# A change to a kernel

A Trainium2 kernel in Tile. Each change is traced through the code before it is run; then its result is given, and at the end why.

## The inputs

From the reference program:

~~~python
D_MODEL = 1024
BATCH = 1
SEQ = 2048
DEPTH = 2
N_MIXERS = 2
N_GLA = (DEPTH + 1) // N_MIXERS
N_RWKV = DEPTH // N_MIXERS
GLA_HEADS = 4
GLA_KEY_WIDTH = D_MODEL // 2
GLA_VAL_WIDTH = D_MODEL
GLA_DK = GLA_KEY_WIDTH // GLA_HEADS
GLA_DV = GLA_VAL_WIDTH // GLA_HEADS
GLA_GATE_RANK = 16
GLA_GATE_NORMALIZER = 16.0
GLA_CHUNK = 64
GLA_IN = 2 * GLA_KEY_WIDTH + 2 * GLA_VAL_WIDTH + GLA_GATE_RANK
RWKV_HEAD = 64
RWKV_WIDTH = D_MODEL
RWKV_HEADS = RWKV_WIDTH // RWKV_HEAD
RWKV_DECAY_RANK = 64
RWKV_ICLR_RANK = 64
RWKV_IN = 4 * RWKV_WIDTH + RWKV_DECAY_RANK + RWKV_ICLR_RANK
RMS_EPS = 1e-6
GN_EPS = 64e-5
kernel_name = "hybrid_gla_rwkv7_interleaved"
_first_inputs = setup_inputs
_narrow_inputs = setup_inputs
~~~

The reference program's inputs, by name, type and shape:

~~~text
x: float32 [1, 2048, 1024]
gla_pre_norm: float32 [1, 1024]
gla_w_in: float32 [1, 1024, 3088]
gla_w_alpha_up: float32 [1, 16, 512]
gla_b_alpha: float32 [1, 512]
gla_head_norm: float32 [1, 256]
gla_w_out: float32 [1, 1024, 1024]
gla_post_norm: float32 [1, 1024]
rwkv_pre_norm: float32 [1, 1024]
rwkv_w_in: float32 [1, 1024, 4224]
rwkv_mu: float32 [1, 4224]
rwkv_w0: float32 [1, 1024]
rwkv_w_decay_up: float32 [1, 64, 1024]
rwkv_a0: float32 [1, 1024]
rwkv_w_iclr_up: float32 [1, 64, 1024]
rwkv_k_k: float32 [1, 1024]
rwkv_k_a: float32 [1, 1024]
rwkv_r_k: float32 [1, 16, 64]
rwkv_ln_w: float32 [1, 1024]
rwkv_ln_b: float32 [1, 1024]
rwkv_w_out: float32 [1, 1024, 1024]
rwkv_post_norm: float32 [1, 1024]
~~~

## The kernel

This version passes the check below. Parts that the changes do not touch are left out, as marked.

~~~python
import heapq
import math
from contextlib import ExitStack
from types import SimpleNamespace
import concourse.bass as bass
import concourse.tile as tile
from concourse import mybir
from concourse._compat import with_exitstack
F32 = mybir.dt.float32
F32R = mybir.dt.float32r
AF = mybir.ActivationFunctionType
ALU = mybir.AluOpType
PSUM = bass.MemoryType.PSUM
DRAM = bass.MemoryType.DRAM
P = 128
T = 2048
# ... lines 17 to 19 left out
NH = T // HALF
TB = 512
NTB = HALF // TB
C = 64
NC_ = TB // C
GH, GDK, GDV = 4, 128, 256
SC = 128
NS = TB // SC
# ... lines 28 to 32 left out
        "gla_post_norm", "rwkv_pre_norm", "rwkv_w_in", "rwkv_mu", "rwkv_w0", "rwkv_w_decay_up", "rwkv_a0",
        "rwkv_w_iclr_up", "rwkv_k_k", "rwkv_k_a", "rwkv_r_k", "rwkv_ln_w", "rwkv_ln_b", "rwkv_w_out",
        "rwkv_post_norm"]
_OUTS = [((1, T, D), "float32")]
def _places(*groups):
    res = {}
    for name, p in groups:
        res.update((f"{name}{j}", q) for j, q in enumerate(p)) if isinstance(p, tuple) else res.update({name: p})
    return res
class Trunk:
    def __init__(self, ctx, tc, ins, out):
        self.tc, self.nc, self.i, self.out = tc, tc.nc, ins, out
        self.sb = ctx.enter_context(tc.tile_pool(name="sb", bufs=1))
        self.pp = ctx.enter_context(tc.tile_pool(name="pp", bufs=1, space=PSUM))
        self.dr = ctx.enter_context(tc.tile_pool(name="dr", bufs=1, space=DRAM))
        self.n = 0
        self.last = {}
        self.clock, self.events = None, []
# ... lines 51 to 57 stand in the diff
        return self.sb.tile([P, *shape], dt, tag=tag, name=f"{tag}_{self.n}", bufs=self.BUFS[tag])
    def const(self, name, shape, dt=F32):
        return self.sb.tile(shape, dt, tag=name, name=name, bufs=1)
    def ps(self, tag, shape):
        self.n += 1
        return self.pp.tile(shape, F32, tag=tag, name=f"ps_{tag}_{self.n}", bufs=self.PB[tag])
    def put(self, name, fn, base=None):
        if self.clock is None:
            fn()
            return
        self.n += 1
        t = (self.clock if base is None else base) + self.PLACE[name]
        heapq.heappush(self.events, (t, self.n, fn))
    def run(self, until):
        while self.events and self.events[0][0] < until:
            self.clock, _, fn = heapq.heappop(self.events)
            fn()
        self.clock = until
    def mm(self, out, lhsT, rhs, start=True, stop=True):
        return self.nc.tensor.matmul(out, lhsT, rhs, start=start, stop=stop)
    def order(self, key, ins):
        prev = self.last.get(key)
        if prev is not None:
            self.tc.add_manual_dep(ins.ins, prev.ins.name,
                                   mybir.DependencyInfo(mybir.DependencyClass.NoSync, mybir.DependencyReason.DATA),
                                   reason="accumulation groups of one bank")
        self.last[key] = ins
    def mm3(self, out, lh, ll, rh, rl, nk, lsel, rsel, key=None, first=True, last=True):
        n = 3 * nk
        j = 0
        for k in range(nk):
            for a, b in ((lh, rh), (lh, rl), (ll, rh)):
                ins = self.mm(out, lsel(a, k), rsel(b, k), start=first and j == 0, stop=last and j == n - 1)
                if key is not None:
                    self.order(key, ins)
                j += 1
    def blocksum(self, out, hi, lo):
        self.mm(out, self.bo, hi, stop=False)
        self.mm(out, self.bo, lo, start=False)
    def split(self, src, hi, lo, quick=False):
        g = self.nc.gpsimd
        if not quick:
            g.tensor_scalar(hi, src, 1.0, 0.0, op0=ALU.mult, op1=ALU.add)
# ... lines 101 to 103 left out
        for c in (slice(0, n), slice(n, 2 * n)):
            self.nc.scalar.copy(hi[:, c], src[:, c])
            self.nc.vector.tensor_sub(lo[:, c], src[:, c], hi[:, c].bitcast(F32))
    def wfetch(self, src, a, b, quick=False, more=None, tags=("wh", "wl", None)):
# ... lines 108 to 111 left out
        st = self.t(tags[2] or ("ws", "Ti")[self.raws % 2], 1024)[:, :w]
        V = lambda t: t.rearrange("p (k c) -> p k c", k=a)
        nc.sync.dma_start(V(st)[:, :, 0:b], src.rearrange("(k p) c -> p k c", p=P))
        if more is not None:
            nc.sync.dma_start(V(st)[:, :, b:], more.rearrange("(k p) c -> p k c", p=P))
        def split():
            hi, lo = (self.t(t, 1024, dt=F32R)[:, :w] for t in tags[:2])
            if quick is not None:
                self.split(st, hi, lo, quick)
                return V(hi), V(lo)
            def part(c):
                c = slice(c * w // 3, (c + 1) * w // 3)
                nc.scalar.copy(hi[:, c], st[:, c])
                nc.gpsimd.tensor_sub(lo[:, c], st[:, c], hi[:, c].bitcast(F32))
            return V(hi), V(lo), [lambda c=c: part(c) for c in range(3)]
        return split
    def eighths(self, src, done, then):
# ... lines 129 to 131 left out
        def load(k):
            st = self.t("qs", TB)
            self.nc.sync.dma_start(st, src[k * P:(k + 1) * P, :])
            def high():
                self.nc.scalar.copy(hi[:, k, :], st)
                self.put("part.low", low)
            def low():
                self.nc.vector.tensor_sub(lo[:, k, :], st, hi[:, k, :].bitcast(F32))
                then()
            self.put("part.high", high)
        return [lambda k=k: load(k) for k in range(NK)]
    def setup(self, ahead=True):
        nc, i = self.nc, self.i
        g = nc.gpsimd
        if ahead:
            staged = [self.t("A", D) for _ in range(4)]
            gb = [self.t("bv", TB) for _ in range(2)]
# ... lines 149 to 153 left out
        ident = self.ident = self.const("ident", [P, P])
        g.memset(ident, 0.0)
        g.affine_select(out=ident, in_=ident, compare_op=ALU.not_equal, fill=1.0, base=0, pattern=[[-1, P]],
                        channel_multiplier=1)
        cc = self.cc = self.const("cc", [P, 6])
        for j, v in enumerate((1.0, 15 * math.log(2.0), GN_EPS, -0.5)):
            g.memset(cc[:, j:j + 1], v)
        self.one, self.c15, self.geps, self.nhalf = (cc[:, j:j + 1] for j in range(4))
# ... lines 162 to 165 left out
        self.ys = [[self.dr.tile([D, TB], F32, tag=f"ys_{l}_{q}", name=f"ys_{l}_{q}", bufs=1)
                    for q in range(NH * NTB)] for l in range(2)]
    def constants(self):
        nc, g, ident = self.nc, self.nc.gpsimd, self.ident
        mk = self.mask = self.const("mask", [P, P])
# ... lines 171 to 188 left out
        for h in (0, 64):
            g.tensor_scalar(cen[h:h + 64, h:h + 64], ident[h:h + 64, h:h + 64], 1.0, -1.0 / 64, op0=ALU.mult,
                            op1=ALU.add)
# ... lines 192 to 194 left out
        X = mybir.AxisListType.X
        nc.vector.tensor_reduce(m4q, ident.rearrange("p (q r c) -> p q r c", q=4, r=4), axis=X, op=ALU.add)
        nc.vector.tensor_reduce(m4, m4q.rearrange("p q r -> p r q"), axis=X, op=ALU.add)
        nc.vector.tensor_reduce(id32, ident.rearrange("p (q j) -> p j q", q=4), axis=X, op=ALU.add)
        m2 = self.m2 = self.const("m2", [P, 2])
        nc.vector.tensor_reduce(m2, m4.rearrange("p (u h) -> p u h", u=2), axis=X, op=ALU.add)
        mask16 = self.mask16 = self.const("mask16", [P, 32])
        g.memset(mask16[:, 16:32], 0.0)
        nc.vector.tensor_reduce(mask16[:, 0:1], id32[:, 16:32], axis=X, op=ALU.add)
        nc.vector.tensor_copy(mask16[:, 1:16], mask16[:, 0:1].broadcast_to([P, 15]))
# ... lines 205 to 207 left out
        self.Q = [self.t(t, GDV) for t in ("Tl", "TD", "TT", "wt")]
# ... lines 209 to 212 left out
    def params(self):
        nc, i = self.nc, self.i
        rows = self.t("L", 1024)
        vecs = [("mu", i["rwkv_mu"], 33), ("w0", i["rwkv_w0"], 8), ("a0", i["rwkv_a0"], 8), ("kk", i["rwkv_k_k"], 8),
                ("ka", i["rwkv_k_a"], 8), ("rk", i["rwkv_r_k"], 8), ("lw", i["rwkv_ln_w"], 8),
                ("lb", i["rwkv_ln_b"], 8), ("ba", i["gla_b_alpha"], 4), ("gh", i["gla_head_norm"], 2)]
        tot = sum(v[2] for v in vecs)
# ... lines 220 to 226 left out
        tp = self.ps("tp", [P, 512])
        nc.tensor.transpose(tp[:, 0:tot], rows[0:tot, 0:P], self.ident[0:tot, 0:tot])
        prm = self.const("prm", [P, tot])
        nc.vector.tensor_copy(prm, tp[:, 0:tot])
# ... lines 231 to 234 left out
        for dst, src, bias in (("omu", "mu", 1.0), ("nw0", "w0", 0.0), ("na0", "a0", 0.0), ("oka", "ka", 1.0)):
            nc.vector.tensor_scalar(self.v[dst], self.v[src], -1.0, bias, op0=ALU.mult, op1=ALU.add)
    def yrows(self, layer, half, j):
        q, c = divmod(8 * half + j, 4)
        return self.ys[layer][q][:, c * P:(c + 1) * P]
    def rstd(self, ss, n):
        nc = self.nc
        w = ss.shape[1]
        u = self.t("s1", 8)
        nc.vector.tensor_scalar(u[:, 0:w], ss, 1.0 / n, RMS_EPS, op0=ALU.mult, op1=ALU.add)
        r = self.t("s1", 8)
        nc.gpsimd.tensor_tensor(r[:, 0:w], u[:, 0:w], self.nhalf.broadcast_to([P, w]), op=ALU.pow)
        return r[:, 0:w]
    def norms(self, src, gb, done, staged=None):
# ... lines 249 to 253 left out
        if staged is None:
            pair = [self.t("A", D) for _ in range(2)]
        def square(j):
# ... lines 257 to 261 left out
            ss = self.t("s1", 8)
            ins = nc.scalar.activation(lo[:, :, j * P:(j + 1) * P], xt.rearrange("p (k c) -> p k c", k=NK), AF.Square,
                                       accum_out=ss[:, 0:1])
            if staged is None:
                self.order("start", ins)
            xts[j], rs[j] = xt, self.rstd(ss[:, 0:1], D)
        def scale(j):
            for kg in range(2):
                c2 = slice(kg * TB, (kg + 1) * TB)
                nc.vector.scalar_tensor_tensor(xts[j][:, c2], xts[j][:, c2], rs[j], gb[kg], op0=ALU.mult, op1=ALU.mult)
        def turn(j, kg):
            cols = slice(j * P, (j + 1) * P)
            tp = self.ps("tp", [P, 4, P])
            for k in range(4):
                nc.tensor.transpose(tp[:, k, :], xts[j][:, (kg * 4 + k) * P:(kg * 4 + k + 1) * P], self.ident)
            o = hi[:, kg * 4:kg * 4 + 4, cols]
            res = nc.scalar.copy(o, tp)
            nc.vector.tensor_sub(lo[:, kg * 4:kg * 4 + 4, cols], tp, o.bitcast(F32))
            return res
        return square, scale, turn
    def prenorm(self, src, gb, done):
        square, scale, turn = self.norms(src, gb, done)
        square(0)
        scale(0)
        for j in range(4):
            if j < 3:
                square(j + 1)
                scale(j + 1)
            for kg in range(2):
                yield self.PRE[0] + self.PRE[1] * (2 * j + kg)
                turn(j, kg)
    def acc(self, py, y, W):
        for k in range(NK):
            if k % 2 == 0:
                yield
            for m, (a, b) in enumerate(((0, 0), (0, 1), (1, 0))):
                self.mm(py, y[a][:, k, :], W[b][:, k, :], start=k == 0 and m == 0, stop=k == NK - 1 and m == 2)
    def outfirst(self, j, y, W):
        py = self.ps("pj", [P, TB])
        yield from self.acc(py, y, W)
        o = self.t(("kx", "rx")[j % 2], TB)
        self.nc.scalar.copy(o, py)
        self.nc.sync.dma_start(self.raw[j * P:(j + 1) * P, :], o)
    def outproj(self, take, W, g, res, dst, raw=None, g2=None, h2=None):
# ... lines 306 to 311 left out
        for ch, t in enumerate(gb2):
            nc.sync.dma_start(t, g2[0, c2(ch)].partition_broadcast(P))
        def finish(half, j, py, ss):
# ... lines 315 to 332 left out
            for ch in range(2):
                nc.vector.scalar_tensor_tensor(hs[ch], xt[ch], r, gb2[ch], op0=ALU.mult, op1=ALU.mult)
                tp = self.ps("ch", [P, 4, P])
# ... lines 336 to 344 left out
        for grp in groups:
            py = {}
# ... lines 347 to 362 left out
    def layer1out(self, x):
# ... lines 364 to 366 left out
        for ch in range(2):
            rh = self.t("R", NK, TB, dt=F32R)
            rl = self.t("R", NK, TB, dt=F32R)
            for k in range(NK):
                st = self.t(("kx", "rx")[k % 2], TB)
# ... lines 372 to 389 left out
        for _ in proj:
# ... lines 391 to 402 left out
        a(o, o, AF.Exp, scale=-1.0)
# ... lines 404 to 455 left out
    def load_alpha(self, h):
        us = self.t("us", 2, P)
        for r in (0, 16, 32):
            self.nc.sync.dma_start(us[r:r + 16, 0, :], self.i["gla_w_alpha_up"][0, :, h * P:(h + 1) * P])
        up = self.uh[0:48, 0, :]
# ... lines 461 to 463 left out
    def start(self, proj, norms, load, fetched, loaded):
        square, scale, turn = norms
# ... lines 466 to 514 left out
    def gla_proj(self, u, half, h, nxt, tbs, hT, take, ads, res):
# ... lines 516 to 528 left out
        def face(tb):
            tp = self.ps("tp", [P, NS, SC])
# ... lines 531 to 536 left out
            pz = self.ps("tp", [P, TB])
# ... lines 538 to 572 left out
        for tb, o in zip(tbs, res):
            v = o[2] = self.t("A", NS, GDV)
            pv = [self.ps(t, [P, w]) for t in ("ch", "ch", "pj", "pj")]
# ... lines 576 to 597 left out
        for which in self.feats(h, (2, 3, 4, 5)):
            W = take()
            for tb, o in zip(tbs, res):
# ... lines 601 to 607 left out
                else:
                    if u % 2 == 0:
                        if b == 0:
                            sg = self.t("ra", 2, TB)
# ... lines 612 to 617 left out
    def gla_rec(self, half, h, tb, span, q, k, v, sg, f):
        nc = self.nc
        at = lambda p: span[0] + span[1] * p
        Q = self.Q[h]
        yield at(self.REC[0])
        pt = self.ps("tp", [P, NS, SC])
# ... lines 624 to 635 left out
        pa = self.ps("tp", [P, NS, SC])
# ... lines 637 to 645 left out
        def pair(tag, x):
            t = self.t(tag, 2, GDV, dt=F32R)
            nc.scalar.copy(t[:, 0], x)
            (nc.vector if tag == "wa" else nc.gpsimd).tensor_sub(t[:, 1], x, t[:, 0].bitcast(F32))
            return t[:, 0], t[:, 1]
        def three(out, a, b, start, stop, key=None):
            for j, (x, y) in enumerate(((0, 0), (0, 1), (1, 0))):
                ins = self.mm(out, a[x], b[y], start=start and j == 0, stop=stop and j == 2)
                if key is not None:
                    self.order(key, ins)
        Qb = self.t("BK", 2, GDV)
        Qf = self.t("y", 2, GDV)
        Qn = Qb[:, 1, :]
        nc.gpsimd.tensor_scalar(Qn, Q, f[:, 4:5], 0.0, op0=ALU.mult, op1=ALU.add)
        og = [self.t("BK", 2, GDV) for _ in range(2)]
        ss = self.t("s1", 8)
        po = None
        Qhl, vhl = pair("wa", Qn), pair("qs", v[:, 0, :])
        for n in range(NS):
            yield at(self.REC[2] + self.REC[3] * n)
            if n % 2 == 0:
                po = self.ps(("y", "x")[n // 2], [P, 2, GDV])
            key = po.tensor.name
            pS = self.ps("tp", [P, GDV])
            three(pS, (kh[:, n, :], kl[:, n, :]), vhl, True, True)
            ab = [((atth[:, n, :], attl[:, n, :]), vhl), ((qh[:, n, :], ql[:, n, :]), Qhl)]
            for j, (a, b) in enumerate(reversed(ab) if n == 0 else ab):
                three(po[:, n % 2, :], a, b, j == 0, j == 1, key)
            if n < NS - 1:
                vhl = pair(("S", "qs")[n % 2], v[:, n + 1, :])
            nc.gpsimd.tensor_scalar(Qf[:, n % 2, :], Qn, f[:, n:n + 1], 0.0, op0=ALU.mult, op1=ALU.add)
            Qn = Q if n == NS - 1 else Qb[:, n % 2, :]
            nc.vector.scalar_tensor_tensor(Qn, pS, f[:, n:n + 1], Qf[:, n % 2, :], op0=ALU.mult, op1=ALU.add)
# ... lines 679 to 687 left out
        for b in range(2):
            yield at(self.REC[4] + self.REC[5] * b)
            pt = self.ps("tp", [P, NS, SC])
            for n in range(NS):
                nc.tensor.transpose(pt[:, n, :], og[n // 2][:, n % 2, b * P:(b + 1) * P], self.ident)
            oT = self.t(("sq", "BK")[b], TB)
            nc.vector.scalar_tensor_tensor(oT, pt.rearrange("p a b -> p (a b)"), self.v["gh"][:, b:b + 1], sg[b],
# ... lines 695 to 697 left out
    def shifted(self, name, pp, blk, o, then):
# ... lines 699 to 701 left out
        def last():
            nc.vector.scalar_tensor_tensor(o, pp, self.v["omu"][:, blk:blk + 1], ts[:, 0:TB], op0=ALU.mult, op1=ALU.add)
            if then is not None:
                then()
            self.put(name + ".carry", lambda: nc.gpsimd.tensor_scalar(cr, ts[:, TB:TB + 1], 1.0, 0.0, op0=ALU.mult,
                                                                      op1=ALU.add))
        def previous():
            nc.scalar.activation(ts[:, 1:TB + 1], pp, AF.Copy, scale=self.v["mu"][:, blk:blk + 1])
            self.put(name + ".sum", last)
        nc.gpsimd.tensor_scalar(ts[:, 0:1], cr, 1.0, 0.0, op0=ALU.mult, op1=ALU.add)
        self.put(name + ".mu", previous)
    def projw(self, name, hT, W, blk, o, then=None):
        pp = self.ps("pj", [P, TB])
        for k in range(NK):
            if k % 2 == 0:
                yield
            for m, (a, b) in enumerate(((0, 0), (0, 1), (1, 0))):
                self.mm(pp, W[a][:, k, :], hT[b][:, k, :], start=k == 0 and m == 0, stop=k == NK - 1 and m == 2)
        self.shifted(name, pp, blk, o, then)
    def lowrank(self, o, res):
        nc = self.nc
        H = (slice(0, 64), slice(64, 128))
        z = o[0:64, :]
        def tanh1():
            nc.scalar.activation(z, z, AF.Exp, scale=-2.0)
            self.put("tanh2", tanh2)
        def tanh2():
            nc.vector.tensor_scalar(z, z, 1.0, None, op0=ALU.add)
# ... lines 730 to 733 left out
        def tanh4():
            nc.vector.tensor_scalar(z, z, 2.0, -1.0, op0=ALU.mult, op1=ALU.add)
            self.put("high", high)
        def high():
            res.extend(self.t(t, TB, dt=F32R) for t in ("xw", "xa"))
            for h, x in zip(H, res):
                nc.scalar.copy(x[h], o[h])
            self.put("low", low)
        def low():
            for h, x in zip(H, res):
                nc.vector.tensor_sub(o[h], o[h], x[h].bitcast(F32))
            self.put("swap", swap)
        def swap():
            ps = self.ps("tp", [P, TB])
            for h in range(2):
                self.mm(ps[H[1 - h]], self.ident[H[h], H[h]], o[H[h]])
            self.put("face", lambda: face(ps))
        def face(ps):
            nc.scalar.copy(res[0][H[1]], ps[H[1]])
            nc.vector.tensor_copy(res[1][H[0]], ps[H[0]])
        self.put("tanh1", tanh1)
    def load_up(self, hp):
        i = self.i
        us = self.up = self.t("us", 2, P)
        for b, w in enumerate((i["rwkv_w_decay_up"], i["rwkv_w_iclr_up"])):
            for h in (0, 64):
                self.nc.sync.dma_start(us[h:h + 64, b, :], w[0, :, hp * P:(hp + 1) * P])
    def split_up(self, j):
        g, us = self.nc.gpsimd, self.up
        if j == 0:
            g.tensor_scalar(self.uh, us, 1.0, 0.0, op0=ALU.mult, op1=ALU.add)
            return
        for b in range(2):
            q = slice(64 * b, 64 * b + 64)
# ... lines 768 to 770 left out
    EARLY = 2
    SPAN = (0.6, 1, 1)
    END = (12, 12, 12, 12)
    def rwkv(self, g, out):
        nc, i = self.nc, self.i
        w, wo = i["rwkv_w_in"][0], i["rwkv_w_out"][0]
        off = dict(kx=8, rx=0, vx=16, sg=24, wa=32)
        steps = [(half, hp, tb) for half in range(NH) for tb in range(NTB) for hp in range(NHP)]
        N = len(steps)
        hT, W, tiles, parts = [], [], {}, []
        keys, blocks = [], []
        for n in range(-1, N + 1):
            m = n + 1
            if m < N:
                keys += [("wa", m)] * (m % NHP == 0) + [("kx", m), ("rx", m), ("vx", m)]
            if n >= N - 1:
                keys += [("out", j) for j in ((0, 1), (2, 3))[n - N + 1]]
            sg = n if n < self.EARLY else n - 1
            keys += [("sg", sg)] * (n >= 0 and (n == 0 or sg >= self.EARLY or n < self.EARLY))
# ... lines 790 to 798 left out
        def fetch():
            nxt.raw = None
            if blocks:
                src, a, b, quick = (*blocks.pop(0), False)[:4]
                st = self.t("ws", 1024)
                nc.sync.dma_start(st.rearrange("p (k c) -> p k c", k=a), src.rearrange("(k p) c -> p k c", p=P))
                nxt.raw = st, quick
        def split(name):
            if nxt.raw is None:
                return
            st, quick = nxt.raw
            pair = []
            ready.append(pair)
            def high():
                hi, lo = (self.t(t, 1024, dt=F32R) for t in ("wh", "wl"))
                pair.extend(x.rearrange("p (k c) -> p k c", k=NK) for x in (hi, lo))
                if quick:
                    self.split(st, hi, lo, True)
                    fetch()
                else:
                    nc.gpsimd.tensor_scalar(hi, st, 1.0, 0.0, op0=ALU.mult, op1=ALU.add)
                    self.put(name + ".low", lambda: low(hi, lo))
            def low(hi, lo):
                nc.gpsimd.tensor_sub(lo, st, hi.bitcast(F32))
                fetch()
            if quick:
                high()
            else:
                self.put(name + ".high", high)
        def more():
            if parts and len(blocks) < 25:
                self.put("part", parts.pop(0))
        def take(name="out"):
            split(name)
            if parts and len(blocks) >= 25 and len(blocks) % self.EVERY == 0:
                self.put("part", parts.pop(0))
            return ready.pop(0)
        def stream():
            for name, m in keys:
# ... lines 838 to 840 left out
                half, hp, tb = steps[m]
                blk = off[name] + (hp if name != "wa" else 0)
# ... lines 843 to 848 left out
                if name == "sg" and (m == 0 or hp == NHP - 1):
# ... lines 850 to 852 left out
                    else:
                        ch = q - NH * NTB
                        parts.extend(self.eighths(wo[:, ch * TB:(ch + 1) * TB], W, more))
# ... lines 856 to 859 left out
        for m, t in enumerate(self.first):
            k = slice(2 * m, 2 * m + 2)
            nc.scalar.copy(hi[:, k, :], t)
            (nc.gpsimd if m == 3 else nc.vector).tensor_sub(lo[:, k, :], t, hi[:, k, :].bitcast(F32))
        self.S = self.t("S", NHP, C)
        nc.gpsimd.memset(self.S, 0.0)
        self.ul = self.t("ul", 2, P, dt=F32R)
        for b in range(2):
            q = slice(64 - 64 * b, 128 - 64 * b)
            nc.gpsimd.tensor_scalar(self.ul[q, b, :], self.ident[q, :], 0.0, 0.0, op0=ALU.mult, op1=ALU.add)
        self.Ti = self.t("Ti", NC_, 2 * C)
        nc.gpsimd.memset(self.Ti, 0.0)
# ... lines 872 to 878 left out
        for _ in range(4 * 4 + 1):
            next(filler)
        self.clock = 0.0
        with self.tc.manual_schedule(engines={mybir.EngineType.PE, mybir.EngineType.DVE, mybir.EngineType.Activation,
                                              mybir.EngineType.Pool}):
            for n in range(N + 3):
                cnt = (12 if n == self.EARLY else 16) + self.MORE[n % NHP] * (n < N - NHP) if n + 1 < N else self.END[n + 1 - N]
                names = [f"f{c}" for c in range(16) if cnt > 12 or c % 4 != 3] + [f"e{c}" for c in range(cnt - 16)]
                for f in names:
                    self.put(f, lambda: next(filler, None), n)
                if n < N:
                    half, hp, tb = steps[n]
                    nx = steps[n + 1][1] if n + 1 < N else None, steps[n + 2][1] if n + 2 < N else None
                    self.step(n, half, hp, tb, tiles["x", n - hp], nx, tiles)
                self.run(n + 1)
            self.run(N + 9)
        self.clock = None
# ... lines 896 to 911 stand in the diff
        ("inv_t", 1.4268), ("inv_tt", 1.5042), ("inv_tt2", 1.7010), ("k_mul", 0.3125), ("k_rate", 0.2612),
# ... lines 913 to 938 stand in the diff
    PRE = 0.2, 0.1
    def merge(self, *gens):
        act = [[next(g, None), j, g] for j, g in enumerate(gens)]
        while True:
            act = [a for a in act if a[0] is not None]
            if not act:
                return
            a = min(act, key=lambda a: (int(a[0] * self.SLOTS + 1e-6), a[1]))
            a[0] = next(a[2], None)
    def step(self, n, half, hp, tb, wa, nx, tiles):
        nc = self.nc
        act, dve, pool = nc.scalar, nc.vector, nc.gpsimd
        col = lambda name: self.v[name][:, hp:hp + 1]
        V3 = lambda a: a.rearrange("p (c t) -> p c t", c=NC_)
        f1 = lambda a: a.rearrange("p c t -> p (c t)")
        H = (slice(0, 64), slice(64, 128))
        hf = [slice(j * NC_ // 2, (j + 1) * NC_ // 2) for j in range(2)]
        put = lambda name, fn: self.put(name, fn, n)
        T = SimpleNamespace()
        def piece(fn):
            put(fn.__name__, fn)
        def pieces(count):
            return lambda fn: [put(f"{fn.__name__}{j}", lambda j=j: fn(j)) for j in range(count)]
        @piece
        def zero():
            T.s = self.t("s", NC_, C + 1)
            pool.memset(T.s[:, :, 0:1], 0.0)
            T.s1 = T.s[:, :, 1:C + 1]
        @piece
        def pw():
            T.pw = self.ps("tp", [P, TB])
            for u in (self.uh, self.ul):
                self.mm(T.pw, u[:, 0, :], wa[0], start=u is self.uh, stop=u is self.ul)
        @piece
        def s_exp():
            act.activation(T.s1, V3(T.pw), AF.Exp, scale=-1.0, bias=col("nw0"))
        @piece
        def s_ln():
            act.activation(T.s1, T.s1, AF.Ln, bias=self.one)
        @piece
        def s_inv():
            act.activation(T.s1, T.s1, AF.Exp, scale=-1.0)
        @piece
        def scan():
            T.ep = self.t("ce", NC_, C + 1)
            dve.tensor_tensor_scan(f1(T.ep), self.m520, f1(T.s), 0.0, op0=ALU.mult, op1=ALU.add)
        @piece
        def e_minus():
            T.em = V3(f1(T.s)[:, 0:TB])
            act.activation(T.em, T.ep[:, :, 1:C + 1], AF.Exp, scale=KAPPA)
        @piece
        def e_plus():
            act.activation(f1(T.ep), f1(T.ep), AF.Exp, scale=-KAPPA)
        @piece
        def ends():
            T.pc = self.t("cs", 8)
            pool.tensor_scalar(T.pc, T.ep[:, :, C], 1.0, 0.0, op0=ALU.mult, op1=ALU.add)
        @piece
        def pa():
            T.pa = self.ps("tp", [P, TB])
            for u in (self.uh, self.ul):
                self.mm(T.pa, u[:, 1, :], wa[1], start=u is self.uh, stop=u is self.ul)
# ... lines 1001 to 1006 left out
        def a_exp():
            T.a = self.t("a", TB)
            act.activation(T.a, T.pa, AF.Exp, scale=-1.0, bias=col("na0"))
        @piece
        def a_ln():
            act.activation(T.a, T.a, AF.Ln, bias=self.one)
        @piece
        def a_inv():
            act.activation(T.a, T.a, AF.Exp, scale=-1.0)
        @pieces(2)
        def ae(j):
            if j == 0:
                T.ae = [self.t(t, NC_ // 2, C) for t in ("TD", "TT")]
            pool.tensor_tensor(T.ae[j], V3(T.a)[:, hf[j]], T.em[:, hf[j]], op=ALU.mult)
        @piece
        def k_rate():
            pool.tensor_scalar(T.a, T.a, col("ka"), col("oka"), op0=ALU.mult, op1=ALU.add)
# ... lines 1024 to 1028 left out
        def kk():
            T.kk = self.t("kkx", TB)
            pool.tensor_scalar(T.kk, tiles["kx", n], col("kk"), 0.0, op0=ALU.mult, op1=ALU.add)
# ... lines 1032 to 1043 left out
        def pn():
            T.pn = self.ps("tp", [P, TB])
            self.blocksum(T.pn, T.hl[:, 0, :], T.hl[:, 1, :])
        @piece
        def n_ln():
            act.activation(T.sq, T.pn, AF.Ln, scale=2.0 ** 30)
        @piece
        def n_exp():
            act.activation(T.sq, T.sq, AF.Exp, scale=-0.5, bias=self.c15)
# ... lines 1053 to 1056 left out
        def bk_k():
            T.bk = self.t("bk", NC_, 3 * C)
            dve.tensor_mul(T.bk[:, :, C:2 * C], V3(T.k), T.em)
        @piece
        def ra_a():
            T.ra = self.t("ra", NC_, 2 * C)
            dve.tensor_mul(T.ra[:, :, 0:C], V3(T.kk), T.ep[:, :, 0:C])
        @pieces(2)
        def bk_b(j):
            dve.scalar_tensor_tensor(T.bk[:, hf[j], 0:C], V3(T.kk)[:, hf[j]], -1.0, T.ae[j], op0=ALU.mult, op1=ALU.mult)
        @piece
        def bk_copy():
            act.copy(T.bk[64:128, :, 2 * C:], T.bk[64:128, :, 0:C])
            T.lh = T.bk[H[0], :, 0:2 * C], T.bk[H[1], :, C:3 * C]
        @piece
        def ra_r():
            T.r = tiles["rx", n]
            pool.tensor_tensor(T.ra[:, :, C:], V3(T.r), T.ep[:, :, 1:C + 1], op=ALU.mult)
        @pieces(2)
        def pv(j):
            if j == 0:
                T.pv = self.ps("tp", [P, NC_ // 2, 2, C])
                T.v = tiles["vx", n]
            for j in (2 * j, 2 * j + 1):
                self.mm(T.pv[:, j], T.v[:, 2 * j * C:2 * (j + 1) * C], self.cen)
        @pieces(2)
        def ve(cg):
            if cg == 0:
                T.ve = [self.t("ve", 4, 2, C) for _ in range(2)]
            v = T.ve[cg]
            for e in range(2):
                for h in range(2):
                    act.copy(v[H[1 - h], e::2, h, :], T.pv[H[e], 2 * cg:2 * cg + 2, h, :])
# ... lines 1090 to 1092 left out
        @piece
        def r_high():
            T.rh = self.t("kkx", TB, dt=F32R)
            act.copy(T.rh, T.r)
        @piece
        def r_low():
            T.rl = self.t("s", TB, dt=F32R)
            dve.tensor_sub(T.rl, T.r, T.rh.bitcast(F32))
        @piece
        def pb():
            T.pb = self.ps("tp", [P, TB])
            self.blocksum(T.pb, T.rh, T.rl)
        @piece
        def bonus():
            T.bv = self.t("bv", TB)
            dve.tensor_mul(T.bv, T.pb, T.v)
        @pieces(4)
# ... lines 1110 to 1116 stand in the diff
                T.pA[cg] = [self.ps("tp", [P, 4, 2 * C]) for _ in range(2)]
            for c in (2 * j, 2 * j + 1):
                for h in range(2):
                    self.mm(T.pA[cg][h][:, c % 4, :], T.lh[h][:, c, :], T.ra[H[h], c, :])
# ... lines 1121 to 1127 stand in the diff
            if j == 0:
                T.AD = self.t("AD", 16, 2, NC_)
# ... lines 1130 to 1136 stand in the diff
                T.pB = [self.ps("tp", [P, NC_, C]) for _ in range(2)]
            for c in range(4 * j, 4 * j + 4):
                for h in range(2):
                    nc.tensor.transpose(T.pB[h][:, c, :], T.lh[h][:, c, :], self.ident[H[h], H[h]])
        @pieces(2)
        def tokens(h):
            if h == 0:
                T.BK = [self.t("BK", 4, 2, C) for _ in range(2)]
            for cg in range(2):
                act.copy(T.BK[cg][:, :, h, :], T.pB[h][:, cg * 4:cg * 4 + 4, :])
        @piece
        def lanes():
            L = self.t("L", 1024)
            T.L = L[:, 0:512].rearrange("p (t s) -> p t s", t=16)
            T.M = L[:, 512:768].rearrange("p (t s) -> p t s", t=16)
            T.E = L[:, 768:1024].rearrange("p (i m) -> p i m", i=32)
            dve.transpose(T.L, T.AD.rearrange("p t u c -> p (t u) c").unsqueeze(2).broadcast_to([P, 32, 2, NC_]))
        @pieces(2)
        def pick(u):
            if u == 0:
                dve.tensor_scalar(T.M, T.L[:, :, 0:16], self.m2[:, 0:1], None, op0=ALU.mult)
            else:
                dve.scalar_tensor_tensor(T.M, T.L[:, :, 16:32], self.m2[:, 1:2], T.M, op0=ALU.mult, op1=ALU.add)
        @pieces(28)
        def elim(j):
            s = 1 + j // 2
            m = 15 - s
            if j % 2 == 0:
                T.u = self.t("pp", 72)[:, 0:m * s].rearrange("p (t j) -> p t j", t=m)
                dve.tensor_mul(T.u, T.M[:, s + 1:16, s:s + 1].broadcast_to([P, m, s]),
                               T.M[:, s:s + 1, 0:s].broadcast_to([P, m, s]))
# ... lines 1168 to 1170 left out
        def unit_diag():
            pool.memset(T.M.rearrange("p t s -> p (t s)")[:, 0:256:17], 1.0)
        @pieces(4)
        def spread(j):
            half, u = divmod(j, 2)
            o, x, k = T.E[:, 16 * u:16 * u + 16, :], T.M[:, :, 8 * half:8 * half + 8], self.m4[:, 2 * u + half:2 * u + half + 1]
            if half == 0:
                dve.tensor_scalar(o, x, k, None, op0=ALU.mult)
            else:
                dve.scalar_tensor_tensor(o, x, k, o, op0=ALU.mult, op1=ALU.add)
        @piece
        def inv_t():
            T.TD = self.t("TD", NC_, 32)
            dve.transpose(T.TD.rearrange("p c (r m) -> p m r c", r=4), T.E.rearrange("p i m -> p m i"))
        @piece
        def inv_tt():
            T.TT = self.t("TT", NC_, 32)
            dve.transpose(f1(T.TT), f1(T.TD))
        @piece
        def pL():
            T.pL = self.ps("x", [P, NC_, 32])
            for c in range(NC_):
# ... lines 1193 to 1199 stand in the diff
            dve.tensor_mul(T.W, T.pL, self.mask16.unsqueeze(1).broadcast_to([P, NC_, 32]))
        @piece
        def pM():
            T.pM = self.ps("x", [P, NC_, 32])
            for c in range(NC_):
                for q in range(4):
                    q = slice(32 * q, 32 * q + 32)
                    self.mm(T.pM[q, c, :], T.TT[q, c, :], T.W[q, c, :])
        @piece
        def inv_add():
            dve.tensor_add(T.TD, T.pM, T.TD)
        @piece
        def inv_tt2():
            dve.transpose(f1(T.TT), f1(T.TD))
        @piece
        def pW():
            T.pW = self.ps("x", [P, NC_, 32])
# ... lines 1217 to 1223 stand in the diff
                T.wt = self.t("wt", NC_, 32)
            a1 = slice(64 * h + 32, 64 * h + 64)
            act.copy(T.wt[a1], T.pW[a1])
        @pieces(4)
        def Ti(q):
            b = slice(32 * q, 32 * q + 32)
            if q < 2:
                act.copy(self.Ti[b, :, b], T.TD[b])
            else:
                pool.tensor_scalar(self.Ti[b, :, b], T.TD[b], 1.0, 0.0, op0=ALU.mult, op1=ALU.add)
        @piece
        def pT():
            T.pT = self.ps("x", [P, NC_, 32])
            for c in range(NC_):
                for h in range(2):
                    a1 = slice(64 * h + 32, 64 * h + 64)
                    self.mm(T.pT[a1, c, :], T.TT[a1, c, :], T.wt[a1, c, :])
        @pieces(2)
        def Tl(h):
# ... lines 1243 to 1253 stand in the diff
                T.X0 = self.t("sq", 4, 2 * C)
            if j == 2:
# ... lines 1256 to 1262 stand in the diff
            if cg:
                T.pX1 = pX
            else:
                T.pX0 = pX
# ... lines 1267 to 1324 stand in the diff
            act.activation(T.y2, T.y, AF.Square)
        @piece
        def y_high():
            T.yh = self.t("sq", TB, dt=F32R)
            act.activation(T.yh, T.y, AF.Square)
        @piece
        def y_low():
            T.yl = self.t("a", TB, dt=F32R)
            dve.tensor_sub(T.yl, T.y2, T.yh.bitcast(F32))
        @piece
        def pg():
            T.pg = self.ps("ch", [P, TB])
            self.blocksum(T.pg, T.yh, T.yl)
        @piece
        def g_ln():
            act.activation(T.y2, T.pg, AF.Ln, scale=1.0 / C, bias=self.geps)
        @piece
        def g_exp():
            act.activation(T.y2, T.y2, AF.Exp, scale=-0.5)
        @piece
        def y_norm():
            pool.tensor_tensor(T.y, T.y, T.y2, op=ALU.mult)
        @piece
        def y_bonus():
            dve.scalar_tensor_tensor(T.y, T.y, col("lw"), T.bv, op0=ALU.mult, op1=ALU.add)
        @piece
        def sg_exp():
            T.g = tiles["sg", n]
            act.activation(T.y2, T.g, AF.Exp, scale=-1.0)
        @piece
        def sg_ln():
            act.activation(T.y2, T.y2, AF.Ln, bias=self.one)
        @piece
        def sg_inv():
            act.activation(T.y2, T.y2, AF.Exp, scale=-1.0)
        @piece
        def sg_mul():
            pool.tensor_tensor(T.g, T.g, T.y2, op=ALU.mult)
        @piece
        def y_gate():
            dve.scalar_tensor_tensor(T.g, T.y, col("lb"), T.g, op0=ALU.add, op1=ALU.mult)
            nc.sync.dma_start(self.ys[1][NTB * half + tb][hp * P:(hp + 1) * P, :], T.g)
# ... lines 1367 to 1391 left out
~~~

## The check

Each version is built for the chip and then run in the instruction-level simulator with its race detector on. The run must end, and the outputs must be finite and agree with the reference within bounds. A version can fail by a data race, a semaphore race, a deadlock, NaN or inf, wrong values, a read of memory that it has not written, or a refusal by the build. The simulator fills memory that was never written with NaN and refuses most reads of bytes that still belong to an earlier tile. Tile gives a tile its slot at its first write; tiles of one tag take their slots in the order in which the code first writes them, while other ready work may be reordered; a deadlock over slots is found when the kernel is built.

## Change 1, to the kernel above

~~~diff
--- before.py
+++ after.py
@@ -51,7 +51,7 @@
         self.raws = 0
     BUFS = dict(R=4, S=1, ul=1, ws=1, Ti=1, wh=2, wl=2, qs=1, A=5, ra=3, ve=5, BK=4, bk=1, kx=2, rx=2, vx=2, sg=2, bv=3, ts=1, s=1, ce=1,
                 a=1, kkx=1, sq=1, y=1, AD=1, L=1, Tl=1, TD=1, TT=1, pp=1, wt=1, wa=1, xw=1, xa=1, us=1,
-                st=4, cs=4, s1=8)
+                cs=4, s1=8)
     PB = dict(pj=2, tp=2, x=1, ch=2, y=1)
     def t(self, tag, *shape, dt=F32):
         self.n += 1
@@ -896,16 +896,15 @@
         for _ in filler:
             pass
     END = (12, 12, 12, 12)
-    PLACE = _places(
-        ("TX", (1.9642, 1.9856, 2.2823, 2.3628)), ("Ti", (1.7211, 1.8763, 1.6703, 1.9007)), ("Tl", (1.8994, 1.8838)),
+    PLACE = _places( ("Ti", (1.7211, 1.8763, 1.6703, 1.9007)), ("Tl", (1.8994, 1.8838)),
         ("X", (1.7106, 1.7241, 1.6413, 1.9238)), ("a_exp", 0.1197), ("a_inv", 0.1681), ("a_ln", 0.1216),
-        ("ae", (0.1924, 0.2177)), ("alpha", (1.8582, 1.9247, 2.3329, 2.1147)), ("bk_b", (0.4215, 0.4536)),
+        ("ae", (0.1924, 0.2177)), ("bk_b", (0.4215, 0.4536)),
         ("bk_copy", 0.4550), ("bk_k", 0.3998), ("bonus", 1.0840), ("diag", (0.6751, 0.7248, 0.7507, 0.7475)),
         ("e", (0.3702, 0.1433, 0.4119, 0.3762)), ("e_minus", 0.1244), ("e_plus", 0.2538),
         ("elim", (0.8700, 0.8890, 0.8899, 0.8950, 0.8963, 0.9509, 0.9536, 0.9633, 0.9637, 0.9830, 1.0073, 1.0099,
           1.0675, 1.0742, 1.1112, 1.1136, 1.1287, 1.1307, 1.1308, 1.1347, 1.1495, 1.1496, 1.1617, 1.1898, 1.1903,
           1.2292, 1.2729, 1.2730)),
-        ("ends", 0.4197), ("ev", (2.0257, 2.1421, 2.2822, 2.3566, 2.4895, 2.6762, 2.7407, 2.8442)),
+        ("ends", 0.4197),
         ("f", (0.1851, 0.0000, 0.1017, 0.6747, 0.3522, 0.8974, 0.4961, 0.4790, 0.6567, 0.3299, 0.4693, 0.2685,
           0.7641, 0.2393, 0.8354, 1.1372)),
         ("face", 0.0152), ("g_exp", 3.6018), ("g_ln", 3.5776), ("high", 0.0429), ("inv_add", 1.6624),
@@ -913,26 +912,28 @@
         ("kk", 0.0000), ("kk_high", 0.2197), ("kk_low", 0.2613), ("kk_sq", 0.2037), ("kx.carry", 0.0000),
         ("kx.high", 0.0333), ("kx.low", 0.0090), ("kx.mu", 0.0000), ("kx.sum", 0.0925), ("lanes", 0.7937),
         ("low", 0.1144), ("low16", 1.4848), ("mask", (0.6106, 0.6639, 0.7474, 0.7436)), ("n_exp", 0.3252),
-        ("n_ln", 0.3236), ("next_state", (2.0869, 2.2337, 2.3229, 2.4517, 2.5656, 2.7072, 2.7806, 3.0673)),
+        ("n_ln", 0.3236),
         ("out.high", 0.0681), ("out.low", 0.0065), ("pA", (0.5597, 0.5762, 0.6998, 0.6999)), ("pB", (0.7726, 0.8133)),
-        ("pL", 1.4802), ("pM", 1.6082), ("pS", (2.0839, 2.1967, 2.3133, 2.4004, 2.5610, 2.6770, 2.7713, 2.8443)),
+        ("pL", 1.4802), ("pM", 1.6082),
         ("pT", 1.8743), ("pW", 1.7057), ("pX", (1.9072, 2.0258)), ("pa", 0.1004), ("part", 0.0158),
-        ("part.high", 0.1685), ("part.low", 0.0069), ("pb", 0.9748),
-        ("pe", (1.9641, 2.1317, 2.2414, 2.3499, 2.4894, 2.6092, 2.7138, 2.7895)), ("pg", 3.5349),
+        ("part.high", 0.1685), ("part.low", 0.0069), ("pb", 0.9748), ("pg", 3.5349),
         ("pick", (0.8325, 0.8476)), ("pn", 0.3124), ("pv", (0.1330, 0.2176)), ("pw", 0.0000), ("r_high", 0.5036),
         ("r_low", 0.7926), ("r_mul", 0.4681), ("ra_a", 0.4276), ("ra_r", 0.4661), ("rx.carry", 0.0791),
         ("rx.high", 0.0388), ("rx.low", 0.0414), ("rx.mu", 0.0264), ("rx.sum", 0.0900), ("s_exp", 0.0737),
         ("s_inv", 0.1069), ("s_ln", 0.1015), ("scan", 0.1217), ("sg.carry", 0.0037), ("sg.high", 0.0510),
         ("sg.low", 0.0981), ("sg.mu", 0.1311), ("sg.sum", 0.0444), ("sg_exp", 3.7623), ("sg_inv", 3.7631),
         ("sg_ln", 3.7630), ("sg_mul", 3.8291),
-        ("sp", (1.8477, 2.1139, 2.2822, 2.3505, 2.5049, 2.6862, 2.7138, 2.8313)),
         ("spread", (1.2802, 1.2833, 1.4209, 1.2856)), ("state", 1.4350), ("swap", 0.3499), ("tanh1", 0.0548),
         ("tanh2", 0.1303), ("tanh3", 0.0000), ("tanh4", 0.0103), ("tokens", (0.8611, 0.9166)), ("unit", 0.4181),
         ("unit_diag", 1.0995), ("up", (0.5939, 0.6638, 0.9101)), ("ve", (0.3293, 0.4031)), ("vx.carry", 0.0949),
         ("vx.high", 0.0035), ("vx.low", 0.1693), ("vx.mu", 0.0639), ("vx.sum", 0.0403), ("wa.carry", 0.0000),
         ("wa.high", 0.0479), ("wa.low", 0.0106), ("wa.mu", 0.0761), ("wa.sum", 0.0037), ("wt", (1.8476, 1.8477)),
-        ("y_bonus", 3.7435), ("y_copy", 3.0224), ("y_gate", 3.9107), ("y_high", 3.4326), ("y_low", 3.4564),
-        ("y_norm", 3.6978), ("y_sq", 3.4327), ("zero", 0.0000),
+        ("y_bonus", 3.7435), ("y_copy", (3.0, 3.02)), ("y_gate", 3.9107), ("y_high", 3.4326), ("y_low", 3.4564),
+        ("y_norm", 3.6978), ("y_sq", 3.4327), ("zero", 0.0000), ("Z", (2.03, 2.06)), ("alpha", (1.93, 1.94, 1.95, 1.96)),
+        ("eye", (1.935, 1.945, 1.955, 1.965)), ("turn", (2.0, 2.04)), ("turned", (2.02, 2.05)),
+        ("pG", (2.07, 2.08, 2.12, 2.13)), ("G", (2.09, 2.10, 2.14, 2.15)),
+        ("pS", (2.11, 2.2, 2.3, 2.4, 2.5, 2.6, 2.7, 2.8)), ("next_state", (2.12, 2.21, 2.31, 2.41, 2.51, 2.61, 2.71, 2.81)),
+        ("py", (2.62, 2.85)),
     )
     SLOTS = 16
     REC = 0.09, 0.15, 0.35, 0.13, 0.9, 0.05
@@ -1110,7 +1111,7 @@
         def pA(j):
             cg = j // 2
             if j == 0:
-                T.A = [self.t("A", 4, 2, 2 * C) for _ in range(2)]
+                T.A = [self.t("A", 4, 2, 2, C) for _ in range(2)]
             if j == 0:
                 T.pA = {}
             if j % 2 == 0:
@@ -1121,7 +1122,8 @@
         @pieces(4)
         def mask(j):
             cg, h = divmod(j, 2)
-            dve.tensor_mul(T.A[cg][:, :, h, :], T.pA[cg][h], self.mask.unsqueeze(1).broadcast_to([P, 4, 2 * C]))
+            V = lambda a: a.rearrange("p c (b t) -> p c b t", b=2)
+            dve.tensor_mul(T.A[cg][:, :, :, h, :], V(T.pA[cg][h]), V(self.mask.unsqueeze(1).broadcast_to([P, 4, 2 * C])))
         @pieces(4)
         def diag(j):
             cg, h = divmod(j, 2)
@@ -1130,7 +1132,7 @@
             for b in range(2):
                 q = slice(64 * h + 32 * b, 64 * h + 32 * b + 32)
                 act.copy(T.AD[q, :, :, cg * 4:cg * 4 + 4].rearrange("p t u c -> p c u t"),
-                         T.A[cg][q, :, h, 32 * b:32 * b + 32].rearrange("p c (u t) -> p c u t", u=2))
+                         T.A[cg][q, :, 0, h, 32 * b:32 * b + 32].rearrange("p c (u t) -> p c u t", u=2))
         @pieces(2)
         def pB(j):
             if j == 0:
@@ -1193,7 +1195,7 @@
                 for h in range(2):
                     for b in range(2):
                         q = slice(64 * h + 32 * b, 64 * h + 32 * b + 32)
-                        self.mm(T.pL[q, c, :], T.A[c // 4][q, c % 4, h, 32 * b:32 * b + 32], T.TD[q, c, :])
+                        self.mm(T.pL[q, c, :], T.A[c // 4][q, c % 4, 0, h, 32 * b:32 * b + 32], T.TD[q, c, :])
         @piece
         def low16():
             T.W = self.t("Tl", NC_, 32)
@@ -1217,7 +1219,7 @@
             for c in range(NC_):
                 for h in range(2):
                     a0, a1 = slice(64 * h, 64 * h + 32), slice(64 * h + 32, 64 * h + 64)
-                    self.mm(T.pW[a1, c, :], T.A[c // 4][a0, c % 4, h, 32:64], T.TD[a0, c, :])
+                    self.mm(T.pW[a1, c, :], T.A[c // 4][a0, c % 4, 0, h, 32:64], T.TD[a0, c, :])
         @pieces(2)
         def wt(h):
             if h == 0:
@@ -1243,11 +1245,6 @@
             a1 = slice(64 * h + 32, 64 * h + 64)
             act.copy(self.Ti[a1, :, 64 * h:64 * h + 32], T.pT[a1])
         @pieces(4)
-        def alpha(j):
-            cg, h = divmod(j, 2)
-            pool.tensor_scalar(T.A[cg][H[h], :, h, 0:C], T.ra[H[h], cg * 4:cg * 4 + 4, 0:C], 1.0, 0.0, op0=ALU.mult,
-                               op1=ALU.add)
-        @pieces(4)
         def X(j):
             cg, h = divmod(j, 2)
             if j == 0:
@@ -1256,7 +1253,7 @@
                 T.X1 = self.t("a", 4, 2 * C)
             X = T.X1 if cg else T.X0
             act.copy(X[H[h], :, 0:C], T.BK[cg][H[h], :, h, :])
-            act.copy(X[H[h], :, C:], T.A[cg][H[h], :, h, C:])
+            act.copy(X[H[h], :, C:], T.A[cg][H[h], :, 1, h, :])
         @pieces(2)
         def pX(cg):
             pX = self.ps("x", [P, 4, 2 * C])
@@ -1267,58 +1264,70 @@
             X = T.X1 if cg else T.X0
             for cc in range(4):
                 self.mm(pX[:, cc, :], self.Ti[:, 4 * cg + cc, :], X[:, cc, :])
+        @pieces(2)
+        def Z(cg):
+            T.Z[cg] = T.X1 if cg else T.X0
+            act.copy(T.Z[cg], T.pX1 if cg else T.pX0)
         @pieces(4)
-        def TX(j):
+        def alpha(j):
             cg, h = divmod(j, 2)
-            pX = T.pX1 if cg else T.pX0
-            act.copy(T.BK[cg][H[h], :, h, :], pX[H[h], :, 0:C])
-            act.copy(T.A[cg][H[h], :, h, C:], pX[H[h], :, C:])
-        T.S, T.sp, T.pe, T.pS = {0: self.S[:, hp, :]}, {}, {}, {}
+            pool.tensor_scalar(T.A[cg][H[h], :, :, h, :], T.ra[H[h], cg * 4:cg * 4 + 4, :].rearrange("p c (b t) -> p c b t", b=2), 1.0, 0.0, op0=ALU.mult, op1=ALU.add)
+        @pieces(4)
+        def eye(j):
+            cg, h = divmod(j, 2)
+            pool.tensor_scalar(T.BK[cg][H[h], :, h, :], self.ident[H[h], H[h]].unsqueeze(1).broadcast_to([64, 4, C]), 1.0,
+                               0.0, op0=ALU.mult, op1=ALU.add)
+        @pieces(2)
+        def turn(cg):
+            T.pt[cg] = self.ps("tp", [P, 4, 2, C])
+            for cc in range(4):
+                nc.tensor.transpose(T.pt[cg][:, cc], T.A[cg][:, cc, 0].rearrange("p h t -> p (h t)"), self.ident)
+        @pieces(2)
+        def turned(cg):
+            act.copy(T.A[cg][:, :, 0], T.pt[cg])
+        @pieces(4)
+        def pG(j):
+            cg = j // 2
+            if j % 2 == 0:
+                T.pG[cg] = [self.ps("tp", [P, 4, 2 * C]) for _ in range(2)]
+            for cc in (2 * (j % 2), 2 * (j % 2) + 1):
+                for h in range(2):
+                    self.mm(T.pG[cg][h][:, cc, :], T.A[cg][H[h], cc, 0].rearrange("p h t -> p (h t)"), T.Z[cg][H[h], cc, :])
+        @pieces(4)
+        def G(j):
+            cg, h = divmod(j, 2)
+            for o, x in ((T.BK[cg][:, :, h, :], slice(0, C)), (T.A[cg][:, :, 1, h, :], slice(C, 2 * C))):
+                dve.tensor_add(o, T.pG[cg][h][:, :, x], o)
+        T.Z, T.pt, T.pG, T.pS, T.py = {}, {}, {}, {}, {}
         @piece
         def state():
-            act.copy(T.ve[0][H[0], 0, 0, :], T.S[0][H[0]])
-            act.copy(T.ve[0][H[1], 0, 1, :], T.S[0][H[1]])
-        @pieces(NC_)
-        def sp(c):
-            T.sp[c] = self.t("st", C)
-            pool.tensor_scalar(T.sp[c], T.S[c], T.pc[:, c:c + 1], 0.0, op0=ALU.mult, op1=ALU.add)
-        @pieces(NC_)
-        def pe(c):
-            cg, cc = divmod(c, 4)
-            T.pe[c] = self.ps("ch", [P, C])
-            for h in range(2):
-                self.mm(T.pe[c][H[h]], T.A[cg][:, cc, h, 0:C], T.ve[cg][:, cc, h, :])
-        @pieces(NC_)
-        def ev(c):
-            cg, cc = divmod(c, 4)
-            act.copy(T.ve[cg][H[0], cc, 0, :], T.pe[c][H[0]])
-            act.copy(T.ve[cg][H[1], cc, 1, :], T.pe[c][H[1]])
+            act.copy(T.ve[0][H[0], 0, 0, :], self.S[H[0], hp, :])
+            act.copy(T.ve[0][H[1], 0, 1, :], self.S[H[1], hp, :])
         @pieces(NC_)
         def pS(c):
             cg, cc = divmod(c, 4)
-            T.pS[c] = self.ps("ch", [P, C])
-            for h in range(2):
-                self.mm(T.pS[c][H[h]], T.BK[cg][:, cc, h, :], T.ve[cg][:, cc, h, :])
-            if c == 0:
-                T.py = self.ps("y", [P, NC_, C])
-            key = T.py.tensor.name
-            for h in range(2):
-                self.order((key, h), self.mm(T.py[H[h], c, :], T.S[c][H[h]], T.ra[H[h], c, C:], stop=False))
-            for h in range(2):
-                self.order((key, h), self.mm(T.py[H[h], c, :], T.ve[cg][:, cc, h, :], T.A[cg][:, cc, h, C:], start=False))
+            T.pS[c] = self.ps("ch", [P, 2, C])
+            self.mm(T.pS[c], T.BK[cg][:, cc], T.ve[cg][:, cc])
         @pieces(NC_)
         def next_state(c):
-            p_c = T.pc[:, c:c + 1]
-            if c < NC_ - 1:
-                v = T.ve[(c + 1) // 4][:, (c + 1) % 4]
-                for h in range(2):
-                    dve.scalar_tensor_tensor(v[H[h], h, :], T.pS[c][H[h]], p_c[H[h]], T.sp[c][H[h]], op0=ALU.mult, op1=ALU.add)
-            T.S[c + 1] = self.t("st", C) if c < NC_ - 1 else self.S[:, hp, :]
-            dve.scalar_tensor_tensor(T.S[c + 1], T.pS[c], p_c, T.sp[c], op0=ALU.mult, op1=ALU.add)
-        @piece
-        def y_copy():
-            T.y = self.t("y", TB)
-            act.copy(T.y, f1(T.py))
+            for h in range(2):
+                o = T.ve[(c + 1) // 4][H[h], (c + 1) % 4, h, :] if c < NC_ - 1 else self.S[H[h], hp, :]
+                x, k = T.pS[c][H[h], h, :], T.pc[H[h], c:c + 1]
+                if h == 0:
+                    dve.tensor_scalar(o, x, k, None, op0=ALU.mult)
+                else:
+                    act.activation(o, x, AF.Copy, scale=k)
+        @pieces(2)
+        def py(cg):
+            T.py[cg] = self.ps("y", [P, 4, 2, C])
+            for cc in range(4):
+                self.mm(T.py[cg][:, cc], T.ve[cg][:, cc], T.A[cg][:, cc, 1])
+        @pieces(2)
+        def y_copy(cg):
+            if cg == 0:
+                T.y = self.t("y", TB)
+            for h in range(2):
+                act.copy(V3(T.y)[H[h], cg * 4:cg * 4 + 4], T.py[cg][H[h], :, h, :])
         @piece
         def y_sq():
             T.y2 = self.t("ce", TB)
~~~

### Trace

1. The hunks, in order.
- BUFS: `st=4` leaves.
- PLACE: `TX`, `ev`, `pe` and `sp` leave. New are `Z`, `eye`, `turn`, `turned`, `pG`, `G` and `py`. `alpha`, `pS` and `next_state` move, and `y_copy` becomes a pair.
- `pA`/`mask`/`diag`: tag A has shape [P,4,2,2,C], index order (chunk, block, head, t).
- `pL`, `pW`, `X`: the new indices into `T.A`.
- `Z`: ACT copies the x bank (`pX0`/`pX1`) back over `X0` (tag sq) or `X1` (tag a).
- `alpha`, `eye`: Pool writes into `T.A` and `T.BK`.
- `turn`, `turned`: PE transposes into tag tp, ACT copies back.
- `pG`, `G`: two tp banks per group, then DVE adds.
- `state`, `pS`, `next_state`: ch banks [P,2,C]; the state lives in `T.ve` and `self.S`.
- `py`, `y_copy`: tag y of PSUM, one bank, now two tiles per step.

2. Sizes. `T.A` holds 4·2·2·64 = 1024 floats, as the old 4·2·128 did. pG tiles are 4·128 = 512 floats, one bank; the py tile is 4·2·64 = 512, one bank. `turn`'s tile is also 512. All fit.

3. Indices of `mask`. `V(T.pA[cg][h])` is [P,4,2,64] and goes to `T.A[cg][:, :, :, h, :]`, so block 0 is the a part and block 1 the r part. `diag`, `pL` and `pW` read block 0 of head h, and `X` reads block 1. These match the old 0:C and C: columns.

4. Algebra. `lh[0]` is (b, k) and `lh[1]` is (k, b), so rows H[h] of head h belong to b and the others to k. `alpha` puts a and r in rows H[h]. `turn` transposes [P,(h t)], so rows H[h] become A_h transposed, and `pG[h]` = A_h·Z_h over 128 rows. Added onto `eye` plus K this gives the full transition; added onto r plus masked k·r it gives the output matrix. `pS[H[h], h]` times p_c is the next state, and `py[H[h], :, h]` is y. The algebra holds, and the unused cross blocks come from written data.

5. Overwrites. `alpha` at 1.93 to 1.96 follows `X3` at 1.9238 and `pW` at 1.7057. `eye3` at 1.965 follows `X3`, which reads BK. `turned` 2.02/2.05 follows `turn` 2.0/2.04. These are in order.

6. Operands. `T.BK[cg][:, cc]` and `T.ve[cg][:, cc]` go in as three-dimensional stationary operands, contiguous, 128 columns. The Trainium skill does not say that the builder objects. The ops in PSUM are on PE, ACT and DVE; Pool touches SBUF only. Nothing here is decided against the build.

7. Slots of x (one bank). `pX0` is at 1.9072, and `pX1` at 2.0258 needs its bank. The reader `Z0` sits at 2.03, whereas the old `TX0`, `TX1` were at 1.9642 and 1.9856. Does PE at `pX1` wait for something that waits for PE? `Z0` on ACT needs only `pX0`; ACT's earlier `turned0` (2.02) needs `turn0` (2.0), ahead of `pX1`. No printed placement of another step has a fraction between .0258 and .03. That stall resolves by itself.

8. Slots of SBUF tag a (`a=1`). `X1` of step n is first written at 1.6413. Previously its last reader was `pX1` at 2.0258. Now `T.Z[1] = T.X1`, written at 2.06 and read by `pG2` at 2.12 and `pG3` at 2.13. Step n+2 runs `a_exp` at 0.1197, which is n+2.1197: `T.a = self.t("a", TB)`. Its first write needs the slot of `X1`(n), so it needs `pG3`(n) finished.

9. Slots of PSUM tag tp (`tp=2`) at the same moment. The pair of `pG0` is written at 2.07 and read by `G` at 2.09 and 2.10. Then `pa` of step n+2 at n+2.1004 takes a slot, whose reader is `a_exp` at n+2.1197. Then `pG2`(n) at 2.12 first writes two tiles, `[self.ps("tp", ...) for _ in range(2)]`, hence both slots. The second of them needs `pa` released, so it needs `a_exp`(n+2) finished.

10. Closing the ring: `a_exp`(n+2) waits for slot a, held by `X1`(n) until `pG2`/`pG3`(n). `pG2`(n) waits for the tp slot of `pa`(n+2), held until `a_exp`(n+2). Tiles of one tag are first written in code order, `pa` precedes the pG pair there, and `manual_schedule` keeps PE in code order, so reordering other ready work cannot help. For n=0: `X1`(0) at 1.6413, `pa`(2) at 2.1004, `a_exp`(2) at 2.1197, `pG2`(0) at 2.12. It is met at the first steps and on every schedule.

11. Slots of PSUM tag y (`y=1`). `py0`(n) is at 2.62, `py1`(n) at 2.85, and `y_copy0` only at 3.0. PE at `py1` waits for `y_copy0`. Between them on ACT stands `Tl` of step n+1 (n+2.8838 and n+2.8994), which reads `pT` of step n+1, placed on PE at n+2.8743, behind `py1`. With both engines in code order under `manual_schedule`, this is a second ring: `py1`, `y_copy0`, `Tl`, `pT`, `py1`.

12. Tag sq: `Z0` in `X0` is last read by `pG1` at 2.08; `kk_sq` of n+2 comes at 2.2037. No ring. The ch banks alternate `pS` with `next_state` 0.01 later, which is in order.

13. Weighing. The values look right. The ring through tags a and tp is certain and met first; the ring through tag y is independent and follows. Since slot cycles are found while scheduling, the forecast is that the build reports a deadlock before any value is computed.

Verdict before the run: it deadlocks (chance of passing: 4 in 100).

### Result

The version deadlocked.

~~~text
DeadlockException: Deadlock detected!
Tile qs_2435_10454 (needed by I-10455, InstDMACopy from kernel.py::134) is waiting for a slot of tag 'qs' of pool 'sb' (bufs=1); all of that tag's slots are held by qs_2367_10180.
Tile us_2474_10679 (needed by I-10680, InstDMACopy from kernel.py::760) is waiting for a slot of tag 'us' of pool 'sb' (bufs=1); all of that tag's slots are held by us_2166_10128.
Tile ws_2412_10343 (needed by I-10344, InstDMACopy from kernel.py::804) is waiting for a slot of tag 'ws' of pool 'sb' (bufs=1); all of that tag's slots are held by ws_2374_10198.
Tile a_2382_10239 (needed by I-10240, InstActivation from kernel.py::1010) is waiting for a slot of tag 'a' of pool 'sb' (bufs=1); all of that tag's slots are held by a_2135_9961.
Tile ps_tp_2384_10242 (needed by I-10244, InstMatmult from kernel.py::77) is waiting for a slot of tag 'tp' of pool 'pp' (bufs=2); all of that tag's slots are held by ps_tp_2379_10223, ps_tp_2383_10241.
If the tiles on a line above must be live at the same time, raise bufs= for their tag or give some of them another tag.
  line 1397, in kernel: with tile.TileContext(nc, schedule_with_timeline_sim=True) as tc:
~~~

## Trying a fix

Steps 8 to 10 found it: a_2382 waits for a_2135, and ps_tp_2384 for ps_tp_2379 beside its partner ps_tp_2383. The repair is to finish `pG` and `G` before `pa`, and to turn outside full tp spans; step 11's y ring and the longer life of `ve` need mending too.

~~~diff
--- before.py
+++ after.py
@@ -929,10 +929,10 @@
         ("vx.high", 0.0035), ("vx.low", 0.1693), ("vx.mu", 0.0639), ("vx.sum", 0.0403), ("wa.carry", 0.0000),
         ("wa.high", 0.0479), ("wa.low", 0.0106), ("wa.mu", 0.0761), ("wa.sum", 0.0037), ("wt", (1.8476, 1.8477)),
-        ("y_bonus", 3.7435), ("y_copy", (3.0, 3.02)), ("y_gate", 3.9107), ("y_high", 3.4326), ("y_low", 3.4564),
-        ("y_norm", 3.6978), ("y_sq", 3.4327), ("zero", 0.0000), ("Z", (2.03, 2.06)), ("alpha", (1.93, 1.94, 1.95, 1.96)),
-        ("eye", (1.935, 1.945, 1.955, 1.965)), ("turn", (2.0, 2.04)), ("turned", (2.02, 2.05)),
-        ("pG", (2.07, 2.08, 2.12, 2.13)), ("G", (2.09, 2.10, 2.14, 2.15)),
+        ("y_bonus", 3.7435), ("y_copy", 3.02), ("y_gate", 3.9107), ("y_high", 3.4326), ("y_low", 3.4564),
+        ("y_norm", 3.6978), ("y_sq", 3.4327), ("zero", 0.0000), ("Z", (1.97, 2.06)), ("alpha", (1.93, 1.94, 1.95, 1.96)),
+        ("eye", (1.935, 1.945, 1.955, 1.965)), ("turn", (1.95, 1.962)), ("turned", (1.955, 1.966)),
+        ("pG", (2.085, 2.086, 2.091, 2.092)), ("G", (2.088, 2.089, 2.095, 2.096)),
         ("pS", (2.11, 2.2, 2.3, 2.4, 2.5, 2.6, 2.7, 2.8)), ("next_state", (2.12, 2.21, 2.31, 2.41, 2.51, 2.61, 2.71, 2.81)),
-        ("py", (2.62, 2.85)),
+        ("py", (2.35, 2.85)),
     )
     SLOTS = 16
@@ -1320,13 +1320,13 @@
         @pieces(2)
         def py(cg):
-            T.py[cg] = self.ps("y", [P, 4, 2, C])
+            if cg == 0:
+                T.py = self.ps("y", [P, NC_, C])
             for cc in range(4):
-                self.mm(T.py[cg][:, cc], T.ve[cg][:, cc], T.A[cg][:, cc, 1])
-        @pieces(2)
-        def y_copy(cg):
-            if cg == 0:
-                T.y = self.t("y", TB)
-            for h in range(2):
-                act.copy(V3(T.y)[H[h], cg * 4:cg * 4 + 4], T.py[cg][H[h], :, h, :])
+                for h in range(2):
+                    self.mm(T.py[H[h], 4 * cg + cc, :], T.ve[cg][:, cc, h, :], T.A[cg][:, cc, 1, h, :])
+        @piece
+        def y_copy():
+            T.y = self.t("y", TB)
+            act.copy(T.y, f1(T.py))
         @piece
         def y_sq():
~~~

`pG` and `G` now run between `bonus` at 2.0840 and `pa` at 2.1004, with both tp slots free; `X1` is released before `a_exp`. One y bank holds both halves until `y_copy`. `py0` at 2.35 frees its `ve` tile before 2.4031, keeping five live. `Z0` precedes `pX1`. The floating time of `swap`, likely clear of these spans, and values never yet computed remain the risks; passing is likely. Chance of passing: 80 in 100.

The patched version passed the check.

The pass confirms the whole patch; no hunk was tested alone, and nothing ran on a chip. It cures the fault. It gives up the joint `py` matmuls over both heads and the early copy of the first half. "`py0` at 2.35 frees its `ve` tile" is inexact: `pS3` at 2.4 reads that tile last, still before 2.4031. A second slot of `a` would break the first ring too, if SBUF has room.

## Why change 1 failed

What decides is that `a` has one slot and `tp` two, that first writes keep code order, and that `manual_schedule` keeps PE in code order; this comes from the code and the settled behaviour of Tile. Before the change, `pX1` at n+2.0258 was the last reader of `X1`, so slot `a` was free before `a_exp`(n+2) at n+2.1197, and no `pG` pair asked for both `tp` banks at once.

On a chip. The build stops while the instructions are being ordered, so no program exists and nothing reaches a chip.

The trace in hindsight. The forecast was right, and steps 8 to 10 decided it.

The trace does not list tag `ve` (five slots), where the printed placements close a further ring. `ve1`(n+2) on ACT at n+2.4031 needs the slot that `py0`(n) frees at n+2.62. On PE, `py0` stands behind `pS4`(n) at n+2.5, which needs the ACT half of `next_state3`(n) at n+2.41, behind `ve1`.

Recounting confirms the second ring of step 11. No run shows either of these two alone. The patched version lacks both: `py0` is at 2.35, and both halves of `py` share one bank until `y_copy` at 3.02.

The pass settles the doubt of step 6 about three-dimensional operands for the build, since `pS` keeps them. The `kk_sq` of step 12 rests on left-out lines.

To carry over. When a change lengthens the life of a tile in a tag with few slots, or asks for two PSUM banks at once under hand-set placements, list every request for those tags from overlapping steps in time order. Check that no holder's last reader waits, through another slot, its data or the order of its engine, for the request that needs the holder's slot.
